# A change to a kernel

A Trainium2 kernel in raw Bass. Each change is traced through the code before it is run; then its result is given, and at the end why.

## The inputs

From the reference program:

~~~python
D_MODEL = 1024
BATCH = 1
SEQ = 256
DEPTH = 2
RET_HEADS = 4
RET_DK = 128
RET_DV = 128
RET_CHUNK = 128
ROPE_BASE = 10000.0
RET_QK_W = RET_HEADS * RET_DK
RET_V_W = RET_HEADS * RET_DV
POOL_WINDOWS = (2, 4, 8, 16)
POOL_GROUPS = 4
POOL_GROUP_DIM = 128
POOL_W = POOL_GROUPS * POOL_GROUP_DIM
SSM_HEADS = 16
SSM_HEAD_DIM = 64
SSM_INNER = SSM_HEADS * SSM_HEAD_DIM
SSM_GROUPS = 2
SSM_STATE = 128
SSM_CONV = 4
SSM_CHUNK = 128
SSM_XBC = SSM_INNER + 2 * SSM_GROUPS * SSM_STATE
FOX_HEADS = 4
FOX_HEAD_DIM = 128
FOX_BLOCK = 128
FOX_W = FOX_HEADS * FOX_HEAD_DIM
N_BRANCH = 4
D_FF = 2816
N_SUBLAYERS = 3
RMS_EPS = 1e-6
GN_EPS = 1e-5
IN_SIZES = (RET_QK_W, RET_QK_W, RET_V_W, RET_V_W, POOL_W, SSM_INNER, SSM_XBC, SSM_HEADS, FOX_W, FOX_W, FOX_W, FOX_HEADS, N_BRANCH * D_MODEL)
IN_WIDTH = 2 * RET_QK_W + 2 * RET_V_W + POOL_W + SSM_INNER + SSM_XBC + SSM_HEADS + 3 * FOX_W + FOX_HEADS + N_BRANCH * D_MODEL
F32 = jnp.float32
_drawn_inputs = setup_inputs
def setup_inputs(seed: int = 0) -> dict:
    key = jax.random.key(seed)
    ks = jax.random.split(key, 24)
    nrm = jax.random.normal
    L, D = DEPTH, D_MODEL
    dt0 = jnp.exp(jax.random.uniform(ks[15], (L, SSM_HEADS), minval=np.log(1e-3), maxval=np.log(1e-1)))
    return {
        "x": nrm(ks[0], (BATCH, SEQ, D), F32),
        "c": nrm(ks[1], (BATCH, D), F32),
        "w_ada": nrm(ks[2], (L, D, 3 * N_SUBLAYERS * D), F32) * D ** -0.5,
        "b_ada": nrm(ks[3], (L, 3 * N_SUBLAYERS * D), F32) * 0.01,
        "norm_pre": 1.0 + 0.05 * nrm(ks[4], (L, N_SUBLAYERS, D), F32),
        "norm_post": 1.0 + 0.05 * nrm(ks[5], (L, N_SUBLAYERS, D), F32),
        "w_ffn_in": nrm(ks[6], (L, 2, D, 2 * D_FF), F32) * D ** -0.5,
        "w_ffn_out": nrm(ks[7], (L, 2, D_FF, D), F32) * D_FF ** -0.5,
        "w_in": nrm(ks[8], (L, D, IN_WIDTH), F32) * D ** -0.5,
        "b_forget": 2.0 + 0.5 * nrm(ks[9], (L, FOX_HEADS), F32),
        "pool_w": nrm(ks[10], (L, POOL_GROUPS, POOL_GROUP_DIM, POOL_GROUP_DIM), F32) * POOL_GROUP_DIM ** -0.5,
        "pool_scale": 1.0 + 0.1 * nrm(ks[11], (L, POOL_W), F32),
        "conv_w": nrm(ks[12], (L, SSM_CONV, SSM_XBC), F32) * SSM_CONV ** -0.5,
        "conv_b": nrm(ks[13], (L, SSM_XBC), F32) * 0.01,
        "dt_bias": dt0 + jnp.log(-jnp.expm1(-dt0)),
        "a_log": jnp.log(jax.random.uniform(ks[14], (L, SSM_HEADS), minval=1.0, maxval=16.0)),
        "d_skip": 1.0 + 0.1 * nrm(ks[16], (L, SSM_HEADS), F32),
        "ssm_norm": 1.0 + 0.05 * nrm(ks[17], (L, SSM_INNER), F32),
        "w_ret_out": nrm(ks[18], (L, RET_V_W, D), F32) * RET_V_W ** -0.5,
        "w_pool_out": nrm(ks[19], (L, POOL_W, D), F32) * POOL_W ** -0.5,
        "w_ssm_out": nrm(ks[20], (L, SSM_INNER, D), F32) * SSM_INNER ** -0.5,
        "w_fox_out": nrm(ks[21], (L, FOX_W, D), F32) * FOX_W ** -0.5,
        "w_out": nrm(ks[22], (L, D, D), F32) * D ** -0.5,
    }
def setup_inputs(seed=0):
    import zlib
    import numpy as np
    out = dict(_drawn_inputs(seed))
    spreads = {}
    factors = {'conv_b': 8.0, 'd_skip': 3.166, 'ssm_norm': 3.044, 'b_ada': 2.692, 'pool_scale': 2.704}
    for name, (base, spread) in spreads.items():
        noise = np.random.default_rng([zlib.crc32(name.encode()), seed]).standard_normal(out[name].shape)
        drawn = base * np.exp(spread * noise) if base else spread * noise
        out[name] = __import__('jax').numpy.asarray(drawn.astype(out[name].dtype))
    for name, factor in factors.items():
        out[name] = (out[name] * factor).astype(out[name].dtype)
    return out
~~~

## The kernel

This version passes the check below. Parts that the changes do not touch are left out, as marked.

~~~python
from contextlib import ExitStack
import numpy as np
import concourse.bass as bass
from concourse import mybir
F32 = mybir.dt.float32
F32R = mybir.dt.float32r
I32 = mybir.dt.int32
ACT = mybir.ActivationFunctionType
ALU = mybir.AluOpType
AX_X = mybir.AxisListType.X
P = 128
D = 1024
T = 256
TT = T // P
KD = D // P
DEPTH = 2
FF = 2816
KF = FF // P
HEADS = 4
SH = 16
SHD = 64
HALF = 512
RMS_EPS = 1e-6
GN_EPS = 1e-5
NEG = -1e30
SUBS = 3 * DEPTH
# ... lines 27 to 31 left out
N_HI = 7
# ... lines 33 to 68 left out
ADA_FIRST = 16
# ... lines 70 to 81 left out
K_ID, K_NEGT, K_ZERO, K_NEGF, K_T0, K_T1, K_COS, K_SIN, K_FIX, K_MEAN, K_DEC = (
    0, 128, 256, 384, 512, 640, 768, 1024, 1280, 1344, 1472)
K_N = K_DEC + HEADS * 384
V_SSMN, V_PSC, V_CB, V_CW, V_B20, V_ALOG, V_DSK = (0, 8, 12, 24, 72, 92, 108)
V_N = 116
# ... lines 87 to 95 left out
    half = P // 2
# ... lines 97 to 112 left out
class Signal:
    def __init__(self, sem, per):
        self.sem, self.per = sem, per
    def at(self, turn, n):
        return turn * self.per + n
class Order:
    def __init__(self, eng, sem):
        self.eng, self.sem, self.n = eng, sem, 0
# ... lines 121 to 123 left out
        return self.n
    def need(self, n):
# ... lines 126 to 134 stand in the diff
        def at(name, shape, dt, offset):
            return nc.alloc_sbuf_tensor_at(name, shape, dt, offset=offset)
        def nbytes(shape):
            n = 4
            for s in shape[1:]:
                n *= s
            return (n + 31) // 32 * 32
        def sb(name, shape, dt=F32):
            off = cursor[0]
            cursor[0] += nbytes(shape)
            assert cursor[0] <= nc.sbuf_usable_end, (name, cursor[0])
            return at(name, shape, dt, off), off
        def sem(name):
            return ctx.enter_context(nc.semaphore(name))
        X, _ = sb("x_res", [P, TT, D])
        Y, _ = sb("y_tok", [P, TT, D])
        HH, _ = sb("h_hi", [P, KD, T], F32R)
        HL, _ = sb("h_lo", [P, KD, T], F32R)
        RAW, raw_off = sb("w_raw", [P, N_RAW, D])
        WL = at("w_lo", [P, N_RAW, D], F32R, raw_off)
        WH, _ = sb("w_hi", [P, N_HI, D], F32R)
        KC, _ = sb("consts", [P, K_N])
        VECS, _ = sb("vectors", [P, DEPTH, V_N])
        ACC, _ = sb("ada_acc", [P, 3 * D])
        SLAB, _ = sb("ada_slab", [P, 2, D])
        AROW, _ = sb("scale_row", [P, D])
        GROW, _ = sb("gate_row", [P, D])
        CS, _ = sb("c_silu", [P, KD])
        ONE, _ = sb("one", [P, 2])
        SY, _ = sb("y_square_sums", [P, 2 * TT])
        SX, _ = sb("x_square_sums", [P, 2 * TT])
# ... lines 166 to 172 stand in the diff
        RSSM, _ = sb("rstd_ssm", [P, TT])
        Z20, _ = sb("z20", [P, 2, 20])
        E20, _ = sb("e20", [P, 2, 20])
        S20, _ = sb("s20", [P, 2, 20])
        Q20, _ = sb("q20", [P, 2, 20])
        R20, _ = sb("r20", [P, 2, 20])
        DTV, _ = sb("dt", [P, 2, 16])
        DA, _ = sb("da", [P, 2, 20])
        AEXP, _ = sb("a_exp", [P, 20])
        ACUM, _ = sb("a_cum", [P, 2, 20])
        MX, _ = sb("fox_max", [P, 2, HEADS])
        SUM, _ = sb("fox_sum", [P, 2, HEADS])
        RIN, _ = sb("fox_rsum", [P, 2, HEADS])
        work = cursor[0]
        cursor_work = [work]
        def wk(name, shape, dt=F32):
            off = cursor_work[0]
            cursor_work[0] += nbytes(shape)
            assert cursor_work[0] <= nc.sbuf_usable_end, (name, cursor_work[0])
            return at(name, shape, dt, off), off
        AH, _ = wk("act_hi", [P, KF, T], F32R)
        AL, _ = wk("act_lo", [P, KF, T], F32R)
        GS, _ = wk("gate_silu", [P, 2, 2, T])
# ... lines 196 to 202 stand in the diff
        XDT, xdt_off = wk("x_dt", [P, TT, D])
        YSH = at("y_ssm_hi", [P, 8, T], F32R, xbc_off)
        YSL = at("y_ssm_lo", [P, 8, T], F32R, xdt_off)
        FQ, fq_off = wk("fox_q", [P, HEADS, T])
        FK, fk_off = wk("fox_k", [P, HEADS, T])
        FV, _ = wk("fox_v", [P, TT, HEADS * P])
# ... lines 209 to 223 left out
        SCF = [at(f"scratch_t{b}", [P, HEADS, T], F32, scr_off + b * HEADS * 384 * 4) for b in range(2)]
# ... lines 225 to 227 left out
        PS = ctx.enter_context(nc.psum_tensor("ps", [P, 8, HALF], F32))
# ... lines 229 to 234 left out
        ident = con(K_ID, P)
        one = ONE[:, 0:1]
        ones = one.to_broadcast([P, P])
        def part(n):
            return ACC[:, n * D:(n + 1) * D]
# ... lines 240 to 245 left out
        ada_first = [sem(f"ada_first_landed{s}") for s in range(ADA_FIRST)]
# ... lines 247 to 252 left out
        a_ok = Signal(sem("scale_row_ready"), 1)
        g_ps = Signal(sem("gate_row_in_psum"), 1)
        g_ok = Signal(sem("gate_row_ready"), 1)
        y0_ps = Signal(sem("y_first_tokens_in_psum"), 1)
        ysq_ok = Signal(sem("y_squared"), 4)
# ... lines 258 to 264 stand in the diff
        gs_ok = Signal(sem("gate_silu_ready"), UNITS)
        a32_ok = Signal(sem("act_full_ready"), UNITS)
# ... lines 267 to 343 left out
        c_landed = sem("c_landed")
        c_ok = sem("c_silu_ready")
# ... lines 346 to 362 stand in the diff
            def chunk(g):
                if g >= CHUNKS:
                    return
                s = max(i for i in range(SUBS) if BASE[i] <= g)
                l, c = s // 3, g - BASE[s]
                if g >= N_RAW:
                    sp.wait_ge(w_used, g - N_RAW + 1)
                r = g % N_RAW
                raw = RAW[:, r, :]
                def load(dst, src):
                    sp.dma_start(dst, src).then_inc(landed[r], 16)
# ... lines 374 to 402 left out
            def slab(t, i):
                m = 24 * t + i - ADA_FIRST
                if m >= 2:
                    sp.wait_ge(ada_used.sem, ada_used.at(t, i - 1))
                sp.dma_start(SLAB[:, m % 2, :], ada_source(t, i)).then_inc(ada_landed[m % 2], 16)
            def bias(t, n, order):
                sp.wait_ge(acc_zero.sem, acc_zero.at(t, order + 1))
                col = (t % 3) * 3 * D + n * D
# ... lines 411 to 452 stand in the diff
                    pre_row(0)
            for g in range(N_RAW):
# ... lines 455 to 461 stand in the diff
                if m < 2:
                    continue
                s, c = ADA_AT[steps[m - 2]]
                s2, c2 = ADA_AT[step]
                asked.setdefault((s2, max(0, c2 - 8) if s2 != s else max(c + 1, c2 - 8)), []).append(step)
            for s in range(SUBS):
                l = s // 3
                for c in range(COUNT[s]):
                    chunk(BASE[s] + c + N_RAW)
                    if s + 1 < SUBS and c == 3:
                        pre_row(s + 1)
                        bias(s + 1, 1, 0)
# ... lines 474 to 481 stand in the diff
                    if s % 3 == 1 and c == 6:
                        sp.wait_ge(fv_ok.sem, fv_ok.at(l, 1))
                        sp.dma_start(PM[:].rearrange("c (g d) -> c g d", g=HEADS),
                                     pool_w[l].rearrange("g c d -> c g d")).then_inc(pm_ok.sem, 16)
# ... lines 486 to 494 stand in the diff
            def weights(g):
                pe.wait_ge(w_lo_pool if splits_on_pool(g) else w_lo, LO_COUNT[g])
                return WH[:, g % N_HI, :], WL[:, g % N_RAW, :]
            def tok(tt):
                return slice(tt * P, (tt + 1) * P)
            def ffn_in(s, c):
                g = BASE[s] + c
                u, q = c // 4, c % 4
                if c == 0:
                    pe.wait_ge(hh_ok.sem, hh_ok.at(s, 3))
                    pe.wait_ge(hl_ok.sem, hl_ok.at(s, 1))
                if c == 1:
                    pe.wait_ge(hl_ok.sem, hl_ok.at(s, 4))
# ... lines 508 to 515 left out
                def halves(kk, t):
                    k = 4 * (q % 2) + kk
                    cs = slice(kk * T + t * P, kk * T + (t + 1) * P)
                    return PS[:, bank, t * T:(t + 1) * T], k, cs
                for kk, t in tiles:
                    out, k, cs = halves(kk, t)
# ... lines 522 to 525 left out
                if c == 0:
                    pe.wait_ge(hl_ok.sem, hl_ok.at(s, 3))
                    for kk, t in tiles:
                        out, k, cs = halves(kk, t)
                        ins = mm(out, wh[:, cs], HL[:, k, :], start=False, stop=False)
                ins.then_inc(w_used, 1)
            def rows_out(wh, wl, hi, lo, k, tt, first, last):
                for half in range(2):
                    out = PS[:, 4 + 2 * tt + half, :]
                    cs = slice(half * HALF, (half + 1) * HALF)
# ... lines 536 to 539 left out
            def out_chunks(s, c0, n, hi, lo, before):
# ... lines 541 to 546 left out
                for tt in range(TT):
                    for k in range(n - TAIL, n):
# ... lines 549 to 552 left out
                        if tt:
# ... lines 554 to 574 stand in the diff
                    cs = slice(half * HALF, (half + 1) * HALF)
                    ins = mm(PS[:, bank + half, :], ones, part(1)[:, cs], start=True, stop=True)
                ins.then_inc(a_ps.sem, 1)
            def first_scale_rows():
                pe.wait_ge(bias_landed[1].sem, bias_landed[1].at(0, 16))
                for half in range(2):
                    cs = slice(half * HALF, (half + 1) * HALF)
                    mm(PS[:, 4 + half, :], ones, part(1)[:, cs], start=True, stop=False)
                for k in range(KD):
                    pe.wait_ge(ada_first[k], 16)
                    for half in range(2):
                        cs = slice(half * HALF, (half + 1) * HALF)
# ... lines 587 to 589 left out
            def gate_sums(t):
                pe.wait_ge(ada_used.sem, ada_used.at(t, 24))
                for half in range(2):
# ... lines 593 to 625 stand in the diff
                            pe.wait_ge(g_ok.sem, g_ok.at(s, 1))
# ... lines 627 to 633 stand in the diff
            def weighted(v, s, h):
                out = quad(4)[:, h, :]
                mm(out, v[:, 0, h * P:(h + 1) * P], s[:, h, 0:T], start=True, stop=False)
                return mm(out[:, P:T], v[:, 1, h * P:(h + 1) * P], s[:, h, T:384], start=False, stop=True)
# ... lines 638 to 648 left out
            def mixer_core(layer, c):
                if c == 14:
                    if layer == 0:
                        pe.wait_ge(small_landed, 16 * N_SMALL)
# ... lines 653 to 780 left out
            def token_chunk(g, j, banks, hi, lo, kn, tts, ks, cols=HALF):
                wh, wl = weights(g)
                for kk in ks:
                    k = len(ks) * j + kk
                    cs = slice(kk * cols, (kk + 1) * cols)
                    for tt in tts:
                        out = PS[:, banks + tt, 0:cols]
                        mm(out, hi[:, k, tok(tt)], wh[:, cs], start=(k == 0), stop=False)
                        mm(out, hi[:, k, tok(tt)], wl[:, cs], start=False, stop=False)
                        ins = mm(out, lo[:, k, tok(tt)], wh[:, cs], start=False, stop=(k == kn - 1))
# ... lines 791 to 801 stand in the diff
                acts = {"ret": (YRH, YRL, yrl_ok), "pool": (YPH, YPL, ypl_ok),
# ... lines 803 to 805 left out
                for i, (name, col, n, by_token) in enumerate(MIX):
# ... lines 807 to 809 left out
                    for j in range(n):
# ... lines 811 to 817 left out
                        if j == 0 and freed[pair] is not None:
                            sig, count = freed[pair]
# ... lines 820 to 829 left out
                        for kk in range(2):
                            k = 2 * j + kk
                            for t in range(4):
                                out = PS[:, 2 * pair + t // 2, (t % 2) * T:(t % 2 + 1) * T]
                                cs = slice(kk * HALF + t * P, kk * HALF + (t + 1) * P)
# ... lines 835 to 857 left out
                def before(k):
                    mixer_core(layer, WOUT + k)
                    if k == 0:
                        pe.wait_ge(rc_ok.sem, rc_ok.at(layer, 1))
# ... lines 862 to 875 stand in the diff
                else:
                    ffn(s)
        @block.scalar
        def _(act):
            fn = act.activation
            state = {"next": 0}
            def split_to(g):
                while state["next"] <= min(g, CHUNKS - 1):
                    n = state["next"]
                    state["next"] += 1
                    act.wait_ge(landed[n % N_RAW], LANDED[n])
                    if n >= N_HI:
                        act.wait_ge(w_used, n - N_HI + 1)
                    width = KD * 20 if landings(n) == 2 else D
                    fn(WH[:, n % N_HI, 0:width], RAW[:, n % N_RAW, 0:width], ACT.Copy).then_inc(w_hi, 1)
            def done(g):
                act.wait_ge(w_used, g)
            def y_square(b, tt):
                s = b - 1
                if tt == 0:
                    act.wait_ge(y0_ps.sem, y0_ps.at(s, 1))
                    if s % 3 == 1 and b < SUBS:
                        act.wait_ge(a_ok.sem, a_ok.at(b, 1))
                else:
                    done(BASE[s + 1])
                    act.wait_ge(ysq_ok.sem, ysq_ok.at(s, 2))
                for half in range(2):
                    if half:
# ... lines 904 to 918 stand in the diff
                    fn(HH[:, 4 * half:4 * half + 4, tt * P:(tt + 1) * P],
                       PS[:, 2 * tt + half, :].rearrange("p (k t) -> p k t", k=4), ACT.Copy).then_inc(hh_ok.sem, 1)
# ... lines 921 to 926 stand in the diff
                    return
                split_to(ts + N_HI)
                x_square(s + 1, 0)
                split_to(ts + N_HI + 1)
# ... lines 931 to 953 left out
            def mixer(s):
                layer = s // 3
                n_gate, n_sz, n_xbc = 0, 0, 0
                for c in range(N_MIX - TAIL):
# ... lines 958 to 1033 left out
                    if c == 56:
                        act.wait_ge(fmx_ok.sem, fmx_ok.at(layer, 1))
                        for h in range(HEADS):
                            for it, cs in ((0, slice(0, P)), (1, slice(P, 384))):
                                ins = fn(SCR[:, 1, h, cs], SCR[:, 1, h, cs], ACT.Exp, bias=MX[:, it, h:h + 1],
                                         accum_out=SUM[:, it, h:h + 1])
# ... lines 1040 to 1048 left out
                    if c == 69:
                        act.wait_ge(fo_ps.sem, fo_ps.at(layer, 1))
                        fn(YFH[:], quad(4), ACT.Copy).then_inc(yfh_ok.sem, 1)
                    if c == 76:
                        act.wait_ge(ro_ps.sem, ro_ps.at(layer, 1))
                        fn(SCF[0][:], quad(4), ACT.Copy).then_inc(ro_ok.sem, 1)
                    if c == 82:
                        act.wait_ge(rc_ok.sem, rc_ok.at(layer, 1))
                        fn(SCF[1][:], SCF[0][:], ACT.Square).then_inc(rsq_ok.sem, 1)
                    if c == 90:
                        act.wait_ge(yr32_ok.sem, yr32_ok.at(layer, 1))
                        fn(YRH[:], SCF[0][:], ACT.Copy).then_inc(yrh_ok.sem, 1)
# ... lines 1061 to 1063 left out
                split_to(BASE[s + 1] - TAIL + N_HI - 2)
                merged_hi(layer, 1)
                boundary(s)
            def merged_hi(layer, p):
                act.wait_ge(mt_ps.sem, mt_ps.at(layer, p + 1))
# ... lines 1069 to 1079 stand in the diff
                else:
                    ffn(s)
        @block.vector
        def _(dve):
            chain = Order(dve, dve_order)
            state = {"next": 0}
            def split_to(g):
                while state["next"] <= min(g, CHUNKS - 1):
                    n = state["next"]
                    state["next"] += 1
                    if splits_on_pool(n):
                        continue
                    dve.wait_ge(w_hi, n + 1)
                    width = KD * 20 if landings(n) == 2 else D
                    dve.tensor_tensor(WL[:, n % N_RAW, 0:width], RAW[:, n % N_RAW, 0:width], WH[:, n % N_HI, 0:width],
                                      ALU.subtract).then_inc(w_lo, 1)
            def done(g):
                dve.wait_ge(w_used, g)
            def ada_step(t, i):
                n, k = PARTS[i // 8], i % 8
                m = 24 * t + i
                if m < ADA_FIRST:
                    dve.wait_ge(ada_first[i], 16)
                    slab = PSLAB[:, i, :]
                else:
                    m -= ADA_FIRST
                    dve.wait_ge(ada_landed[m % 2], 16 * (m // 2 + 1))
                    slab = SLAB[:, m % 2, :]
                if k == 0:
                    dve.wait_ge(bias_landed[n].sem, bias_landed[n].at(t, 16))
                else:
                    dve.wait_ge(ada_used.sem, ada_used.at(t, i))
                dve.scalar_tensor_tensor(part(n), slab, CS[:, k:k + 1], part(n), ALU.mult, ALU.add)\
                    .then_inc(ada_used.sem, 1)
            def scale_row(t, bank):
                dve.wait_ge(a_ps.sem, a_ps.at(t, 1))
                dve.wait_ge(pre_landed.sem, pre_landed.at(t, 16))
                row = AROW[:].rearrange("p (b n) -> p b n", b=2)
                dve.scalar_tensor_tensor(row, PS[:, bank:bank + 2, :], 1.0, row, ALU.add, ALU.mult).then_inc(a_ok.sem, 1)
            def gate_row(t):
                dve.wait_ge(g_ps.sem, g_ps.at(t, 1))
                dve.wait_ge(post_landed.sem, post_landed.at(t, 16))
# ... lines 1122 to 1134 stand in the diff
                    dve.wait_ge(y0_ps.sem, y0_ps.at(s, 1))
                    dve.wait_ge(g_ok.sem, g_ok.at(s, 1))
                else:
                    done(BASE[s + 1])
                for half in (1, 0):
                    if half == 0:
                        dve.wait_ge(ysq_ok.sem, ysq_ok.at(s, 2 * tt + 1))
                    cs = slice(half * HALF, (half + 1) * HALF)
# ... lines 1143 to 1175 stand in the diff
                    ts = slice(tt * P, (tt + 1) * P)
                    dve.tensor_tensor(HL[:, hs, ts], PS[:, 2 * tt + half, :].rearrange("p (k t) -> p k t", k=4),
                                      HH[:, hs, ts], ALU.subtract).then_inc(hl_ok.sem, 1)
            def boundary(s):
                b = s + 1
                split_to(BASE[b])
                y_gate(b, 0)
                x_update(b, 0)
                if b == SUBS:
# ... lines 1185 to 1200 stand in the diff
                places = ada_places(s)
                for c in range(N_FFN - TAIL):
# ... lines 1203 to 1216 left out
                    split_to(g + 4)
                    if c == (13 if s == 0 else 3):
# ... lines 1219 to 1228 stand in the diff
            def branch(layer, i, n):
                name, col, _, _ = MIX[i]
                done(BASE[3 * layer + 1] + MIX_AT[i] + MIX[i][2])
                dve.wait_ge(gate_ok.sem, gate_ok.at(layer, n + 1))
                src = PS[:, 2:4, :]
                out = Y[:, :, col:col + HALF]
                if name == "pool":
                    dve.tensor_tensor(out, GATE[:], src, ALU.mult).then_inc(pooled_out.sem, 1)
# ... lines 1237 to 1242 left out
                else:
                    dve.tensor_tensor(GATE[:], GATE[:], src, ALU.mult).then_inc(gmul_ok.sem, 1)
# ... lines 1245 to 1261 left out
            def mixer(s):
# ... lines 1263 to 1440 left out
                split_to(BASE[s + 1] - 1)
                if s + 1 < SUBS:
# ... lines 1443 to 1465 stand in the diff
                else:
                    ffn(s)
        @block.gpsimd
        def _(pool):
            chain = Order(pool, pool_order)
# ... lines 1471 to 1477 left out
            def zero(t, n):
                pool.memset(part(n), 0.0).then_inc(acc_zero.sem, 1)
# ... lines 1480 to 1522 left out
            def rotate(layer, n):
                dst = RK if n else RQ
# ... lines 1525 to 1561 left out
            for s in range(SUBS):
                if s % 3 == 1:
# ... lines 1564 to 1572 stand in the diff
    nc = _bacc.Bacc("TRN2", target_bir_lowering=False, num_devices=1)
    arrays, args = {}, []
    for name in _INS:
# ... lines 1576 to 1581 stand in the diff
    args.append(nc.dram_tensor("out", (1, T, D), F32, kind="ExternalOutput").ap())
    build(nc, *args)
    r = _run(nc, [arrays], core_ids=[0])
    return r.results[0]["out"]
~~~

## The check

Each version is built for the chip and then run in the instruction-level simulator with its race detector on. The run must end, and the outputs must be finite and agree with the reference within bounds. A version can fail by a data race, a semaphore race, a deadlock, NaN or inf, wrong values, a read of memory that it has not written, or a refusal by the build. The simulator fills memory that was never written with NaN and refuses most reads of bytes that still belong to an earlier tile.

## Change 1, to the kernel above

~~~diff
--- before.py
+++ after.py
@@ -126,9 +126,21 @@
         self.eng.wait_ge(self.sem, n)
     def __call__(self, ins):
         self.need(self.mark(ins))
-def build(nc, x_d, c_d, w_ada, b_ada, norm_pre, norm_post, w_ffn_in, w_ffn_out, w_in, b_forget, pool_w, pool_scale,
-          conv_w, conv_b, dt_bias, a_log, d_skip, ssm_norm, w_ret_out, w_pool_out, w_ssm_out, w_fox_out, w_out,
-          consts_d, out_d):
+def vector_table(b_forget, pool_scale, conv_w, conv_b, dt_bias, a_log, d_skip, ssm_norm):
+    t = np.zeros((P, DEPTH, V_N), np.float32)
+    for l in range(DEPTH):
+        t[:, l, V_SSMN:V_SSMN + 8] = ssm_norm[l].reshape(8, P).T
+        t[:, l, V_PSC:V_PSC + 4] = pool_scale[l].reshape(4, P).T
+        t[:, l, V_CB:V_CB + 12] = conv_b[l].reshape(12, P).T
+        t[:, l, V_CW:V_CW + 48] = conv_w[l].reshape(48, P).T
+        t[:, l, V_B20:V_B20 + 16] = dt_bias[l]
+        t[:, l, V_B20 + 16:V_B20 + 20] = b_forget[l]
+        t[:, l, V_ALOG:V_ALOG + 16] = a_log[l]
+        t[0:64, l, V_DSK:V_DSK + 8] = d_skip[l, 0::2]
+        t[64:128, l, V_DSK:V_DSK + 8] = d_skip[l, 1::2]
+    return t
+def build(nc, x_d, c_d, w_ada, b_ada, norm_pre, norm_post, w_ffn_in, w_ffn_out, w_in, pool_w, w_ret_out, w_pool_out,
+          w_ssm_out, w_fox_out, w_out, vecs_d, consts_d, out_d):
     with ExitStack() as ctx:
         ctx.enter_context(nc.allow_non_contiguous_dma(reason="small per-layer vectors"))
         cursor = [(nc.sbuf_base + 63) // 64 * 64]
@@ -166,7 +178,11 @@
         NV, _ = sb("newton_v", [P, 8])
         NT, _ = sb("newton_t", [P, 8])
         NH, _ = sb("newton_nh", [P, TT])
-        NP, _ = sb("newton_part", [P, TT])
+        SV, _ = sb("square_part", [P, TT])
+        RT, _ = sb("root", [P, TT])
+        EPS, _ = sb("eps", [P, 1])
+        DUMMY, _ = sb("dummy", [P, 1])
+        DG, _ = sb("rstd_diagonal", [P, TT, P])
         RB, _ = sb("rstd_tok", [P, TT])
         TB, _ = sb("newton_tb", [P, TT])
         RSTD, _ = sb("rstd", [P, 8])
@@ -196,7 +212,6 @@
         A32, _ = wk("act_full", [P, 2, 2, T])
         cursor_work[0] = work
         PSLAB, _ = wk("ada_slab_first", [P, ADA_FIRST, D])
-        VROWS, _ = wk("vector_rows", [P, DEPTH, P])
         cursor_work[0] = work
         SZ, _ = wk("z_silu", [P, 8, T])
         XBC, xbc_off = wk("xbc", [P, 12, T])
@@ -258,7 +273,10 @@
         yg_ok = Signal(sem("y_gated"), 4)
         x_ok = Signal(sem("x_updated"), 4)
         xsq_ok = Signal(sem("x_squared"), 4)
-        f_ok = Signal(sem("x_normed"), 4)
+        yrt_ok = Signal(sem("y_root_ready"), 2)
+        xrt_ok = Signal(sem("x_root_ready"), 2)
+        part_ok = Signal(sem("square_part_ready"), 4)
+        f_ok = Signal(sem("x_scaled_ready"), 2)
         t_ps = Signal(sem("h_in_psum"), 4)
         hh_ok = Signal(sem("h_hi_ready"), 4)
         hl_ok = Signal(sem("h_lo_ready"), 4)
@@ -346,17 +364,13 @@
         ident_landed = sem("identity_landed")
         x_landed = [sem(f"x_landed{tt}") for tt in range(TT)]
         small_landed = sem("small_inputs_landed")
-        rows_landed = sem("vector_rows_landed")
         dec_landed = sem("retention_decays_landed")
         one_ok = sem("ones_ready")
         zero_ok = sem("a_exp_tail_ready")
-        vt_ps = sem("vectors_in_psum")
-        vt_ok = sem("vectors_ready")
         stored = sem("result_stored")
         dve_order = sem("dve_order")
         pool_order = sem("pool_order")
-        N_SMALL = 1 + DEPTH * 5
-        N_ROWS = DEPTH * 4
+        N_SMALL = 2
         block = ctx.enter_context(nc.Block())
         @block.sync
         def _(sp):
@@ -411,42 +425,23 @@
                 sp.dma_start(part(n)[0:1, :], b_ada[t // 3:t // 3 + 1, col:col + D]).then_inc(bias_landed[n].sem, 16)
             def pre_row(t):
                 if t:
-                    sp.wait_ge(f_ok.sem, f_ok.at(t - 1, 4))
+                    sp.wait_ge(f_ok.sem, f_ok.at(t - 1, 2))
                 sp.dma_start(AROW[:], norm_pre[t // 3, t % 3, :].partition_broadcast(P)).then_inc(pre_landed.sem, 16)
             def post_row(t):
                 if t:
                     sp.wait_ge(yg_ok.sem, yg_ok.at(t - 1, 4))
                 sp.dma_start(GROW[:], norm_post[t // 3, t % 3, :].partition_broadcast(P)).then_inc(post_landed.sem, 16)
-            def small_inputs():
-                for l in range(DEPTH):
-                    for dst, src in (
-                        (VROWS[0:8, l, :], ssm_norm[l, :].rearrange("(r q) -> r q", q=P)),
-                        (VROWS[8:12, l, :], pool_scale[l, :].rearrange("(r q) -> r q", q=P)),
-                        (VROWS[12:24, l, :], conv_b[l, :].rearrange("(r q) -> r q", q=P)),
-                        (VROWS[24:72, l, :], conv_w[l].rearrange("s (r q) -> (s r) q", q=P)),
-                    ):
-                        yield dst, src, rows_landed
-                    for dst, src in (
-                        (VECS[:, l, V_B20:V_B20 + 16], dt_bias[l, :].partition_broadcast(P)),
-                        (VECS[:, l, V_B20 + 16:V_B20 + 20], b_forget[l, :].partition_broadcast(P)),
-                        (VECS[:, l, V_ALOG:V_ALOG + 16], a_log[l, :].partition_broadcast(P)),
-                        (VECS[0:64, l, V_DSK:V_DSK + 8], d_skip[l, 0:16:2].partition_broadcast(64)),
-                        (VECS[64:128, l, V_DSK:V_DSK + 8], d_skip[l, 1:16:2].partition_broadcast(64)),
-                    ):
-                        yield dst, src, small_landed
-                yield KC[:, P:K_DEC], consts_d[:, P:K_DEC], small_landed
-                yield KC[:, K_DEC:K_N], consts_d[:, K_DEC:K_N], dec_landed
+            small_inputs = [(VECS[:], vecs_d, small_landed), (KC[:, P:K_DEC], consts_d[:, P:K_DEC], small_landed),
+                            (KC[:, K_DEC:K_N], consts_d[:, K_DEC:K_N], dec_landed)]
             def first_slab(i):
                 sp.dma_start(PSLAB[:, i, :], ada_source(0, i)).then_inc(ada_first[i], 16)
             sp.dma_start(CS[:], c_d.rearrange("a (k p) -> p (a k)", p=P)).then_inc(c_landed, 16)
             first_slab(0)
-            first_slab(8)
             for order, n in enumerate(PARTS):
                 bias(0, n, order)
-            for i in range(1, 8):
+            for i in range(1, ADA_FIRST):
                 first_slab(i)
-                first_slab(8 + i)
-                if i == 3:
+                if i == 7:
                     for tt in range(TT):
                         sp.dma_start(X[:, tt, :], x_d[0, tt * P:(tt + 1) * P, :]).then_inc(x_landed[tt], 16)
                     sp.dma_start(KC[:, 0:P], consts_d[:, 0:P]).then_inc(ident_landed, 16)
@@ -455,7 +450,6 @@
                 chunk(g)
             slab(0, ADA_FIRST)
             slab(0, ADA_FIRST + 1)
-            later = list(small_inputs())
             asked = {}
             steps = [(0, i) for i in range(ADA_FIRST, 24)] + [(t, i) for t in range(1, SUBS) for i in range(24)]
             for m, step in enumerate(steps):
@@ -474,8 +468,8 @@
                         bias(s + 1, 0, 1)
                     if c == 1:
                         post_row(s)
-                    if s == 0 and c >= 4 and later:
-                        dst, src, sig = later.pop(0)
+                    if s == 0 and c in (30, 40, 50):
+                        dst, src, sig = small_inputs[(c - 30) // 10]
                         sp.dma_start(dst, src).then_inc(sig, 16)
                     if s + 1 < SUBS and c == (18 if s == 0 else 6):
                         bias(s + 1, 2, 2)
@@ -486,9 +480,11 @@
                     for step in asked.get((s, c), ()):
                         slab(*step)
             for tt in range(TT):
-                sp.wait_ge(x_ok.sem, x_ok.at(SUBS - 1, 2 * tt + 2))
-                sp.dma_start(out_d[0, tt * P:(tt + 1) * P, :], X[:, tt, :]).then_inc(stored, 16)
-            sp.wait_ge(stored, 16 * TT)
+                for half in range(2):
+                    cs = slice(half * HALF, (half + 1) * HALF)
+                    sp.wait_ge(x_ok.sem, x_ok.at(SUBS - 1, 2 * tt + half + 1))
+                    sp.dma_start(out_d[0, tt * P:(tt + 1) * P, cs], X[:, tt, cs]).then_inc(stored, 16)
+            sp.wait_ge(stored, 32 * TT)
         @block.tensor
         def _(pe):
             mm = pe.matmul
@@ -554,21 +550,24 @@
                             ins.then_inc(w_used, 1)
                     if tt == 0:
                         ins.then_inc(y0_ps.sem, 1)
-            def shifts(b, tt):
+            def shifts(b, tt, last=False):
                 if tt == 0:
                     pe.wait_ge(ada_used.sem, ada_used.at(b, 16))
                 elif b:
                     pe.wait_ge(ysq_ok.sem, ysq_ok.at(b - 1, 4))
                 for k in range(KD):
-                    mm(PS[:, 2 * tt + k // 4, (k % 4) * P:(k % 4 + 1) * P], part(0)[:, k * P:(k + 1) * P], ones,
-                       start=(k % 4 == 0), stop=False)
-            def h_turn(b, tt):
+                    ins = mm(PS[:, 2 * tt + k // 4, (k % 4) * P:(k % 4 + 1) * P], part(0)[:, k * P:(k + 1) * P], ones,
+                             start=(not last and k % 4 == 0), stop=(last and k % 4 == 3))
+                    if last and k % 4 == 3:
+                        ins.then_inc(t_ps.sem, 1)
+            def h_turn(b, tt, first=False):
+                pe.wait_ge(f_ok.sem, f_ok.at(b, tt + 1))
                 for half in range(2):
-                    pe.wait_ge(f_ok.sem, f_ok.at(b, 2 * tt + half + 1))
                     for k in range(4 * half, 4 * half + 4):
-                        ins = mm(PS[:, 2 * tt + half, (k % 4) * P:(k % 4 + 1) * P], Y[:, tt, k * P:(k + 1) * P], ident,
-                                 start=False, stop=(k % 4 == 3))
-                    ins.then_inc(t_ps.sem, 1)
+                        ins = mm(PS[:, 2 * tt + half, (k % 4) * P:(k % 4 + 1) * P], Y[:, tt, k * P:(k + 1) * P], DG[:, tt, :],
+                                 start=(first and k % 4 == 0), stop=(not first and k % 4 == 3))
+                    if not first:
+                        ins.then_inc(t_ps.sem, 1)
             def scale_sums(t, bank):
                 pe.wait_ge(ada_used.sem, ada_used.at(t, 8))
                 for half in range(2):
@@ -593,33 +592,27 @@
                     cs = slice(half * HALF, (half + 1) * HALF)
                     ins = mm(PS[:, 4 + half, :], ones, part(2)[:, cs], start=True, stop=True)
                 ins.then_inc(g_ps.sem, 1)
-            def between(b):
-                if b == SUBS:
-                    return
-                shifts(b, 0)
-                h_turn(b, 0)
-                shifts(b, 1)
+            def gate_row_sums(b):
                 pe.wait_ge(yg_ok.sem, yg_ok.at(b - 1, 2))
+                pe.wait_ge(xsq_ok.sem, xsq_ok.at(b, 2))
                 gate_sums(b)
             def ffn(s):
                 f = 2 * (s // 3) + (s % 3) // 2
-                h_turn(s, 1)
+                if s:
+                    shifts(s, 0)
+                    h_turn(s, 0)
+                    shifts(s, 1)
+                    gate_row_sums(s)
+                    h_turn(s, 1)
                 for c in range(N_IN):
                     if s == 0 and c == 12:
                         gate_sums(0)
                     if c == A_SUM_FFN and s + 1 < SUBS:
                         pe.wait_ge(g_ok.sem, g_ok.at(s, 1))
                         scale_sums(s + 1, 4)
-                    if s == 0 and c == 40:
-                        pe.wait_ge(rows_landed, 16 * N_ROWS)
-                        for l in range(DEPTH):
-                            ins = pe.transpose(PS[:, 7, l * 72:(l + 1) * 72], VROWS[0:72, l, :], KC[0:72, K_ID:K_ID + 72])
-                        ins.then_inc(vt_ps, 1)
                     ffn_in(s, c)
                 def before(k):
                     if k == 0:
-                        if s == 0:
-                            pe.wait_ge(vt_ok, 1)
                         if s + 1 < SUBS:
                             pe.wait_ge(a_ok.sem, a_ok.at(s + 1, 1))
                         else:
@@ -627,7 +620,6 @@
                     if k % 2 == 0:
                         pe.wait_ge(al_ok.sem, al_ok.at(f, k // 2 + 1))
                 out_chunks(s, N_IN, KF, AH, AL, before)
-                between(s + 1)
             def scores(q, k, h):
                 mm(PS[:, 4 + h, 0:T], k[:, h, 0:P], q[:, h, :], start=True, stop=True)
                 return mm(PS[:, 4 + h, T:384], k[:, h, P:T], q[:, h, P:T], start=True, stop=True)
@@ -791,11 +783,18 @@
                 return ins
             def mixer(s):
                 layer = s // 3
+                shifts(s, 0)
+                h_turn(s, 0)
                 pe.wait_ge(yg_ok.sem, yg_ok.at(s - 1, 4))
-                pe.wait_ge(hl_ok.sem, hl_ok.at(s, 2))
+                pe.wait_ge(xsq_ok.sem, xsq_ok.at(s, 4))
                 for j in range(4):
+                    if j == 2:
+                        gate_row_sums(s)
+                        shifts(s, 1)
+                        h_turn(s, 1)
+                    if j % 2 == 0:
+                        pe.wait_ge(hl_ok.sem, hl_ok.at(s, j // 2 + 1))
                     token_chunk(BASE[s] + j, j, 6, HH, HL, KD, (0,), range(2))
-                h_turn(s, 1)
                 pe.wait_ge(hl_ok.sem, hl_ok.at(s, 4))
                 for j in range(4):
                     token_chunk(BASE[s] + j, j, 6, HH, HL, KD, (1,), range(2)).then_inc(w_used, 1)
@@ -862,14 +861,13 @@
                     if k % 4 == 0:
                         pe.wait_ge(ml_ok.sem, ml_ok.at(layer, k // 4 + 1))
                 out_chunks(s, WOUT, KD, YSH, YSL, before)
-                between(s + 1)
             pe.wait_ge(one_ok, 1)
             pe.wait_ge(c_ok, 1)
             first_scale_rows()
-            shifts(0, 0)
-            shifts(0, 1)
-            pe.wait_ge(ident_landed, 16)
-            h_turn(0, 0)
+            h_turn(0, 0, first=True)
+            h_turn(0, 1, first=True)
+            shifts(0, 0, last=True)
+            shifts(0, 1, last=True)
             for s in range(SUBS):
                 if s % 3 == 1:
                     mixer(s)
@@ -904,15 +902,33 @@
                         act.wait_ge(yg_ok.sem, yg_ok.at(s, 2 * tt + 1))
                     n = 2 * tt + half
                     fn(PS[:, 2 + half, :], PS[:, 4 + n, :], ACT.Square, accum_out=SY[:, n:n + 1]).then_inc(ysq_ok.sem, 1)
+                    if half == 0:
+                        act.wait_ge(ysq_ok.sem, ysq_ok.at(s, n + 1))
+                        fn(SV[:, tt:tt + 1], SY[:, n:n + 1], ACT.Identity, scale=1.0 / D, bias=EPS[:]).then_inc(part_ok.sem, 1)
+                act.wait_ge(ysq_ok.sem, ysq_ok.at(s, 2 * tt + 2))
+                act.wait_ge(part_ok.sem, parts(s + 1, 0, tt))
+                fn(RT[:, tt:tt + 1], SY[:, 2 * tt + 1:2 * tt + 2], ACT.Sqrt, scale=1.0 / D, bias=SV[:, tt:tt + 1])\
+                    .then_inc(yrt_ok.sem, 1)
             def x_square(b, tt):
                 for half in range(2):
                     if b:
                         act.wait_ge(x_ok.sem, x_ok.at(b - 1, 2 * tt + half + 1))
                     elif half == 0:
                         act.wait_ge(x_landed[tt], 16)
+                        act.wait_ge(xsq_ok.sem, 2 * tt)
                     n = 2 * tt + half
                     cs = slice(half * HALF, (half + 1) * HALF)
-                    fn(Y[:, tt, cs], X[:, tt, cs], ACT.Square, accum_out=SX[:, n:n + 1]).then_inc(xsq_ok.sem, 1)
+                    fn(PS[:, (4 + n) if b else 6 + half, :], X[:, tt, cs], ACT.Square, accum_out=SX[:, n:n + 1])\
+                        .then_inc(xsq_ok.sem, 1)
+                    if half == 0:
+                        act.wait_ge(xsq_ok.sem, xsq_ok.at(b, n + 1))
+                        fn(SV[:, tt:tt + 1], SX[:, n:n + 1], ACT.Identity, scale=1.0 / D, bias=EPS[:]).then_inc(part_ok.sem, 1)
+                act.wait_ge(xsq_ok.sem, xsq_ok.at(b, 2 * tt + 2))
+                act.wait_ge(part_ok.sem, parts(b, 1, tt))
+                fn(RT[:, tt:tt + 1], SX[:, 2 * tt + 1:2 * tt + 2], ACT.Sqrt, scale=1.0 / D, bias=SV[:, tt:tt + 1])\
+                    .then_inc(xrt_ok.sem, 1)
+            def parts(b, which, tt):
+                return tt + 1 if b == 0 else 2 + 4 * (b - 1) + 2 * tt + which + 1
             def h_hi(b, tt):
                 for half in range(2):
                     act.wait_ge(t_ps.sem, t_ps.at(b, 2 * tt + half + 1))
@@ -921,6 +937,7 @@
             def boundary(s):
                 n, ts = BASE[s + 1], BASE[s + 1] - TAIL
                 split_to(ts + N_HI - 1)
+                fn(DUMMY[:], one, ACT.Sqrt)
                 y_square(s + 1, 0)
                 if s + 1 == SUBS:
                     y_square(s + 1, 1)
@@ -1069,11 +1086,13 @@
                 fn(YSH[:, 4 * p:4 * p + 4, :], quad(4 if p == 0 else 0), ACT.Copy).then_inc(mh_ok.sem, 1)
             act.wait_ge(c_landed, 16)
             fn(CS[:], CS[:], ACT.Silu).then_inc(c_ok, 1)
+            act.wait_ge(one_ok, 1)
             x_square(0, 0)
             x_square(0, 1)
-            split_to(N_HI - 1)
+            split_to(1)
             h_hi(0, 0)
             h_hi(0, 1)
+            split_to(4)
             for s in range(SUBS):
                 if s % 3 == 1:
                     mixer(s)
@@ -1122,13 +1141,17 @@
                 row = GROW[:].rearrange("p (b n) -> p b n", b=2)
                 dve.scalar_tensor_tensor(row, PS[:, 4:6, :], 1.0 if t % 3 == 1 else 0.5, row, ALU.mult, ALU.mult)\
                     .then_inc(g_ok.sem, 1)
-            def root(tt):
+            def negative_half(tt, sums):
+                nh = NH[:, tt:tt + 1]
+                chain(dve.tensor_scalar(nh, sums[:, 2 * tt:2 * tt + 1], -0.5 / D, -0.5 * RMS_EPS, ALU.mult, ALU.add))
+            def root(tt, sums):
                 nh, r, t = NH[:, tt:tt + 1], RB[:, tt:tt + 1], TB[:, tt:tt + 1]
-                chain(dve.tensor_scalar(r.bitcast(I32), nh.bitcast(I32), -0.5,
-                                        float(0x5f3759df - (1 << 22) - (1 << 30)), ALU.mult, ALU.add))
-                for _ in range(3):
-                    chain(dve.tensor_scalar(t, r, nh, r, ALU.mult, ALU.mult))
-                    chain(dve.tensor_scalar(r, t, 1.5, r, ALU.add, ALU.mult))
+                chain(dve.scalar_tensor_tensor(nh, sums[:, 2 * tt + 1:2 * tt + 2], -0.5 / D, nh, ALU.mult, ALU.add))
+                return nh, r, t
+            def refined(nh, r, t, tt):
+                chain(dve.reciprocal(r, RT[:, tt:tt + 1]))
+                chain(dve.scalar_tensor_tensor(t, r, nh, r, ALU.mult, ALU.mult))
+                chain(dve.scalar_tensor_tensor(r, t, 1.5, r, ALU.add, ALU.mult))
             def y_gate(b, tt):
                 s = b - 1
                 if tt == 0:
@@ -1143,33 +1166,39 @@
                     dve.tensor_tensor(Y[:, tt, cs], PS[:, 4 + 2 * tt + half, :], GROW[:, cs], ALU.mult).then_inc(yg_ok.sem, 1)
             def x_update(b, tt):
                 s = b - 1
-                part0 = NP[:, tt:tt + 1]
-                chain(dve.tensor_scalar(part0, SY[:, 2 * tt:2 * tt + 1], -0.5 / D, -0.5 * RMS_EPS, ALU.mult, ALU.add))
+                negative_half(tt, SY)
                 dve.wait_ge(ysq_ok.sem, ysq_ok.at(s, 2 * tt + 2))
-                chain(dve.scalar_tensor_tensor(NH[:, tt:tt + 1], SY[:, 2 * tt + 1:2 * tt + 2], -0.5 / D, part0,
-                                               ALU.mult, ALU.add))
-                root(tt)
+                regs = root(tt, SY)
+                dve.wait_ge(yrt_ok.sem, yrt_ok.at(s, tt + 1))
+                refined(*regs, tt)
                 for half in range(2):
                     dve.wait_ge(yg_ok.sem, yg_ok.at(s, 2 * tt + 2 - half))
                     cs = slice(half * HALF, (half + 1) * HALF)
                     dve.scalar_tensor_tensor(X[:, tt, cs], Y[:, tt, cs], RB[:, tt:tt + 1], X[:, tt, cs], ALU.mult, ALU.add)\
                         .then_inc(x_ok.sem, 1)
+            def x_scale(b, tt):
+                if tt == 0:
+                    dve.wait_ge(a_ok.sem, a_ok.at(b, 1))
+                if b == 0:
+                    dve.wait_ge(x_landed[tt], 16)
+                for half in range(2):
+                    if b:
+                        dve.wait_ge(x_ok.sem, x_ok.at(b - 1, 2 * tt + half + 1))
+                    cs = slice(half * HALF, (half + 1) * HALF)
+                    dve.tensor_tensor(Y[:, tt, cs], X[:, tt, cs], AROW[:, cs], ALU.mult)
             def x_root(b, tt):
-                part0 = NP[:, tt:tt + 1]
                 dve.wait_ge(xsq_ok.sem, xsq_ok.at(b, 2 * tt + 1))
-                chain(dve.tensor_scalar(part0, SX[:, 2 * tt:2 * tt + 1], -0.5 / D, -0.5 * RMS_EPS, ALU.mult, ALU.add))
+                negative_half(tt, SX)
                 dve.wait_ge(xsq_ok.sem, xsq_ok.at(b, 2 * tt + 2))
-                chain(dve.scalar_tensor_tensor(NH[:, tt:tt + 1], SX[:, 2 * tt + 1:2 * tt + 2], -0.5 / D, part0,
-                                               ALU.mult, ALU.add))
-                root(tt)
-            def x_norm(b, tt):
-                dve.wait_ge(a_ok.sem, a_ok.at(b, 1))
-                for half in range(2):
-                    cs = slice(half * HALF, (half + 1) * HALF)
-                    dve.scalar_tensor_tensor(Y[:, tt, cs], X[:, tt, cs], RB[:, tt:tt + 1], AROW[:, cs], ALU.mult, ALU.mult)\
-                        .then_inc(f_ok.sem, 1)
-            def h_lo(b, tt):
-                for half in range(2):
+                regs = root(tt, SX)
+                dve.wait_ge(xrt_ok.sem, xrt_ok.at(b, tt + 1))
+                refined(*regs, tt)
+            def x_diagonal(b, tt):
+                if b == 0 and tt == 0:
+                    dve.wait_ge(ident_landed, 16)
+                dve.tensor_scalar(DG[:, tt, :], ident, RB[:, tt:tt + 1], None, ALU.mult).then_inc(f_ok.sem, 1)
+            def h_lo(b, tt, halves=(0, 1)):
+                for half in halves:
                     n = 2 * tt + half + 1
                     dve.wait_ge(hh_ok.sem, hh_ok.at(b, n))
                     hs = slice(4 * half, 4 * half + 4)
@@ -1185,16 +1214,23 @@
                     y_gate(b, 1)
                     x_update(b, 1)
                     return
+                x_scale(b, 0)
+                x_root(b, 0)
+                x_diagonal(b, 0)
                 split_to(BASE[b] + 1)
-                x_root(b, 0)
-                x_norm(b, 0)
                 y_gate(b, 1)
                 x_update(b, 1)
-                h_lo(b, 0)
-                x_root(b, 1)
-                x_norm(b, 1)
                 if b % 3 == 1:
+                    h_lo(b, 0)
+                    x_scale(b, 1)
+                    x_root(b, 1)
+                    x_diagonal(b, 1)
                     split_to(BASE[b] + 3)
+                else:
+                    x_scale(b, 1)
+                    x_root(b, 1)
+                    x_diagonal(b, 1)
+                    h_lo(b, 0)
                 h_lo(b, 1)
             def ffn(s):
                 f = 2 * (s // 3) + (s % 3) // 2
@@ -1219,10 +1255,6 @@
                         gate_row(s)
                     if c == A_SUM_FFN + 1 and s + 1 < SUBS:
                         scale_row(s + 1, 4)
-                    if s == 0 and c == 41:
-                        dve.wait_ge(vt_ps, 1)
-                        dve.tensor_copy(VECS[:, :, 0:72], PS[:, 7, 0:144].rearrange("p (l v) -> p l v", l=DEPTH))\
-                            .then_inc(vt_ok, 1)
                     for t, i in places.get(c, ()):
                         ada_step(t, i)
                 boundary(s)
@@ -1443,23 +1475,28 @@
                     scale_row(s + 1, 2)
                 merged_lo(layer, 1)
                 boundary(s)
+            dve.memset(EPS[:], RMS_EPS)
             dve.memset(ONE[:], 1.0).then_inc(one_ok, 1)
             dve.memset(AEXP[:, 16:20], 1.0).then_inc(zero_ok, 1)
             dve.wait_ge(zero_ok, 1)
             dve.wait_ge(c_ok, 1)
             dve.sem_inc(ada_used.sem, 8)
-            for i in range(8, 12):
-                ada_step(0, i)
             x_root(0, 0)
             x_root(0, 1)
-            for i in range(12, ADA_FIRST):
+            x_diagonal(0, 0)
+            x_diagonal(0, 1)
+            for i in range(8, 11):
                 ada_step(0, i)
             scale_row(0, 4)
-            x_norm(0, 0)
-            x_norm(0, 1)
+            x_scale(0, 0)
+            x_scale(0, 1)
+            dve.sem_inc(f_ok.sem, 2)
+            for i in range(11, ADA_FIRST):
+                ada_step(0, i)
             split_to(0)
             h_lo(0, 0)
             h_lo(0, 1)
+            split_to(3)
             for s in range(SUBS):
                 if s % 3 == 1:
                     mixer(s)
@@ -1564,9 +1601,9 @@
                     mixer(s)
                 else:
                     ffn(s)
-_INS = ["x", "c", "w_ada", "b_ada", "norm_pre", "norm_post", "w_ffn_in", "w_ffn_out", "w_in", "b_forget", "pool_w",
-        "pool_scale", "conv_w", "conv_b", "dt_bias", "a_log", "d_skip", "ssm_norm", "w_ret_out", "w_pool_out",
-        "w_ssm_out", "w_fox_out", "w_out"]
+_INS = ["x", "c", "w_ada", "b_ada", "norm_pre", "norm_post", "w_ffn_in", "w_ffn_out", "w_in", "pool_w", "w_ret_out",
+        "w_pool_out", "w_ssm_out", "w_fox_out", "w_out"]
+_SMALL = ["b_forget", "pool_scale", "conv_w", "conv_b", "dt_bias", "a_log", "d_skip", "ssm_norm"]
 def kernel(**inputs):
     import concourse.bacc as _bacc
     from concourse.bass_utils import run_bass_kernel_spmd as _run
@@ -1576,6 +1613,9 @@
         a = np.ascontiguousarray(inputs[name])
         arrays[f"in_{name}"] = a
         args.append(nc.dram_tensor(f"in_{name}", a.shape, mybir.dt.from_np(a.dtype), kind="ExternalInput").ap())
+    vectors = vector_table(*(np.asarray(inputs[name]) for name in _SMALL))
+    arrays["in_vectors"] = vectors
+    args.append(nc.dram_tensor("in_vectors", vectors.shape, F32, kind="ExternalInput").ap())
     table = constant_table()
     arrays["in_consts"] = table
     args.append(nc.dram_tensor("in_consts", table.shape, F32, kind="ExternalInput").ap())
~~~

### Trace

1. Hunks in order.
- `vector_table` on the host, `vecs_d` replaces eight inputs.
- New tiles SV, RT, EPS, DUMMY, DG; NP and VROWS go.
- Signals `yrt_ok`, `xrt_ok` (2 per turn), `part_ok`; `f_ok` falls from 4 to 2 per turn; `rows_landed`, `vt_ps`, `vt_ok` go; `N_SMALL = 2`.
- SP: `pre_row` waits `f_ok.at(t - 1, 2)`; three small DMAs at c = 30, 40, 50; slabs in plain order; stores by halves.
- PE: `shifts` with `last`, `h_turn` with `first` and DG as moving operand; `between` is split up; the mixer's start is reordered.
- ACT: Sqrt roots, SV partial sums, squares into PSUM.
- DVE: `x_scale`, `x_root`, `x_diagonal`, `refined`; new prologue order.
- Host argument lists.

2. Vector table. VECS is [P, DEPTH, 116] and `t` has the same shape. `conv_w[l].reshape(48, P).T` gives column 12·s + r, the same row order as the removed `"s (r q) -> (s r) q"`. d_skip keeps even heads on partitions 0–63 and odd heads on 64–127. `small_landed` is incremented by VECS and KC[P:K_DEC], so 2 × 16 = 32 = `16 * N_SMALL`. The argument order (weights, vectors, consts, out) matches `build`. Closed.

3. Stores. x_ok is 4 per turn; the waits are 2·tt + half + 1 while `x_update` writes halves 0, 1 in order. Four stores of 16 make 64 = `32 * TT`. Closed.

4. Could `x_square(0, 1)` overwrite banks 6–7 while `x_square(0, 0)` is still writing? `act.wait_ge(xsq_ok.sem, 2 * tt)` waits for 2. PE's early banks are 4–5 in `first_scale_rows` and 0–3 in `h_turn`. Closed.

5. EPS is memset on DVE just before ONE, whose increment gives `one_ok`; ACT waits `one_ok` ≥ 1 before `x_square`. On one in-order Vector queue the later completion covers the earlier memset. DUMMY is written and never read. Closed.

6. RT reuse. `y_square` writes RT[tt], DVE reads it in `refined`, then `x_update` increments x_ok. `x_square(b, tt)` waits x_ok before its Sqrt writes RT[tt]. Ordered.

7. `part_ok` counts. `parts` returns tt + 1 for b = 0, and 2 + 4(b − 1) + 2·tt + which + 1 afterwards. Trip b = 0: values 1, 2. Trip b = 1 in the order y0, x0, y1, x1: 3, 4, 5, 6, where the count agrees for the printed y0, x0 (the later calls are left out). Last trip, b = 6: 2 + 20 = 22 increments came before. `y_square(6, 0)` makes 23 and waits 23. Next, `if s + 1 == SUBS: y_square(s + 1, 1)` followed by `return`: no x_square runs between, so the increment makes 24, while the wait is `parts(6, 0, 1)` = 2 + 20 + 2 + 0 + 1 = 25. No other printed line increments `part_ok`. ACT would stop there, `yrt_ok.at(5, 2)` = 12 would not arrive, DVE's `x_update(6, 1)` would wait, and the last two stores would never issue. This is a hang at the very end of the run, if the run gets that far.

8. `f_ok` in the prologue. `x_diagonal` carries `.then_inc(f_ok.sem, 1)` for every b, 0 included. DVE's prologue order is: x_root(0, 0), x_root(0, 1), x_diagonal(0, 0) making f_ok = 1, x_diagonal(0, 1) making 2, ada_steps 8–10, scale_row(0, 4), x_scale(0, 0), x_scale(0, 1), then `dve.sem_inc(f_ok.sem, 2)` making 4. Does PE wait for the scaled rows? `h_turn(0, 0)` waits `f_ok.at(0, 1)` = 0·2 + 1 = 1, and `h_turn(0, 1)` waits 2. Both values are met by the diagonals alone.

9. What does PE read then? `Y[:, tt, k * P:(k + 1) * P]` is the stationary operand. Its writer at b = 0 is now only `x_scale(0, tt)`; the old Square into Y was removed and goes to PSUM. Is there another order from x_scale to h_turn? PE's program before it is `one_ok`, `c_ok`, `first_scale_rows`, which waits `bias_landed[1]` and `ada_first[0..7]`. None of these follows x_scale; on the contrary, `scale_row` waits `a_ps`, which `first_scale_rows` increments, and `x_scale` waits `a_ok` after it. So the only link between x_scale's writes and PE's reads is `f_ok`, and its values 1 and 2 come before those writes in DVE's order.

10. By time: after f_ok = 1, DVE still has the second diagonal, three [P, 1024] ada_steps, scale_row and x_scale(0, 0), while PE needs only that count. PE's read therefore comes ahead of DVE's write on the natural schedule, of bytes of `y_tok` no printed line has filled. The same pair (PE reads Y, DVE writes Y) is unordered in both tt, a race the detector can name when x_scale writes.

11. The extra 2 also shifts later turns. After b = 0 f_ok stands at 4 rather than 2. `h_turn(1, 0)` in the mixer waits `f_ok.at(1, 1)` = 3 and `h_turn(1, 1)` waits 4: both already met, so DG and Y of turn 1 would be read without any order against `x_diagonal(1, tt)`. Besides, `sem_inc` stands alone; the Trainium skill's PSUM page says that an increment on a sequencer-only instruction does not signal completion of earlier engine work, so even the final 2 would not cover x_scale's last writes.

12. Other new operands. `refined` takes r and RT from SBUF [P, 1]; `x_diagonal` scales `ident` by RB, legal on the Vector engine; the ACT Square with PSUM output is fp32, which the PSUM page permits. `shifts(0, *, last=True)` follows `h_turn(first=True)`: start is set at k % 4 = 0 on each bank only in h_turn, stop and t_ps in shifts, so t_ps still gets 4 per turn. No fault there.

13. Weighing. Two faults follow from printed lines: the `f_ok` count that lets PE read Y and later DG without order (prologue, on every schedule), and the `part_ok` wait of 25 against 24 at the end. The first comes far earlier. It would show as an unordered access pair on `y_tok` between PE and DVE; the same read also meets NaN fill, so an unwritten-read or NaN report is the rival naming. The forecast is a data race.

Verdict before the run: it fails with a data race (chance of passing: 3 in 100).

### Result

The version read memory that it had not written, or went out of bounds.

~~~text
RuntimeError: Attempt to read data for sbuf tensor y_tok_50 (id: 7) accessed memory that's uninitialized
~~~

## Trying a fix

Steps 8 to 10 found it: the diagonals at b = 0 raise f_ok to 1 and 2 before x_scale fills Y, so h_turn(0, 0) reads y_tok_50 unwritten, as the message says. The repair raises those counts after x_scale. Step 7's wait of 25 against 24 is mended too.

~~~diff
--- before.py
+++ after.py
@@ -929,5 +929,5 @@
                     .then_inc(xrt_ok.sem, 1)
             def parts(b, which, tt):
-                return tt + 1 if b == 0 else 2 + 4 * (b - 1) + 2 * tt + which + 1
+                return tt + 1 if b == 0 else 2 + 4 * (b - 1) + (2 * tt if b < SUBS else tt) + which + 1
             def h_hi(b, tt):
                 for half in range(2):
@@ -1484,12 +1484,11 @@
             x_root(0, 0)
             x_root(0, 1)
-            x_diagonal(0, 0)
-            x_diagonal(0, 1)
             for i in range(8, 11):
                 ada_step(0, i)
             scale_row(0, 4)
             x_scale(0, 0)
+            x_diagonal(0, 0)
             x_scale(0, 1)
-            dve.sem_inc(f_ok.sem, 2)
+            x_diagonal(0, 1)
             for i in range(11, ADA_FIRST):
                 ada_step(0, i)
~~~

Each diagonal now follows its x_scale on the Vector queue, as in later turns, so f_ok counts 1 and 2 cover Y and DG, and turn 1 again waits for 3 and 4. The last trip's part_ok waits become 23 and 24, which its increments reach. The remaining risk lies in unprinted readers of VECS, the left-out call order in boundary, and a race in reused PSUM banks that the early stop hid. Chance of passing: 77 in 100.

The patched version passed the check.

The run confirms the order behind the first fault; the patched version was not run on a chip. It cures it: counts 1 and 2 follow the writes of Y. The `parts` hunk was not tested alone, so its need is not proven. The message names only the tensor; `h_turn` comes from the code. Given up is the early place of the two prologue diagonals, which now wait behind `scale_row`.

## Why change 1 failed

A semaphore count orders only what precedes its increment; the rule is in the code, where `x_scale` carries no increment and relies on the later `x_diagonal`. Before the change each `f_ok` increment sat on `x_norm`'s own write of Y, one per half, and `h_turn` waited for each half. A chip would be harmed too, though not run: the TensorE and VectorE queues are independent, so the matmul would multiply whatever SBUF held.

The trace in hindsight. Steps 8 to 10 reached the cause and its order. Step 13 named the unwritten read only as the rival and forecast "a data race". The race pair needs `x_scale`'s write as well as the read, and step 10 had already placed that write after the read. `x_scale` also waits behind `scale_row`, which waits for `a_ps`; the tensor engine likely raises that in the left-out end of `first_scale_rows`, before `h_turn`. So the simulator refuses the read first. The check's own text lists such a read as a failure.

Step 5 rests on one Vector queue's later completion covering an earlier memset, and cites no page for it; the patched version keeps those lines, and the race detector reported nothing there.

The second fault, step 7's wait for 25 against a count of 24, is right by the printed lines, but no run reached it unmended. In the patched version `parts(6, 0, 1)` is 2 + 20 + 1 + 0 + 1 = 24. Step 11's surplus of 2 on `f_ok` is gone as well.

To carry over. When a change makes one signal stand for several writes, check at each call site, the prologue included, that all of them come before the increment. When the reader runs ahead of the buffer's first writer, expect the unwritten read to be reported before any race.
